# A change to a kernel

A Trainium2 kernel in Tile. Each change is traced through the code before it is run; then its result is given, and at the end why.

## The inputs

From the reference program:

~~~python
D_MODEL = 2048
BATCH = 1
SEQ = 256
DEPTH = 1
GRID_W = 64
CTX_LEN = 256
EPS = 1e-6
ATT_HEADS = 16
ATT_KV_HEADS = 4
ATT_GROUP = ATT_HEADS // ATT_KV_HEADS
ATT_HEAD_DIM = 128
ATT_WIDTH = ATT_HEADS * ATT_HEAD_DIM
ATT_KV_WIDTH = ATT_KV_HEADS * ATT_HEAD_DIM
WINDOW = 128
Q_BLOCK = 128
ROPE_BASE = 10000.0
HG_HEADS = 16
HG_EXPAND = 128
HG_HEAD_V = 128
HG_FDIM = HG_HEADS * HG_EXPAND
HG_VDIM = HG_HEADS * HG_HEAD_V
CHUNK = 64
LB_REST_INIT = 1.5
N_BRANCH = 2
OFF_ATT_Q = 0
OFF_ATT_K = OFF_ATT_Q + ATT_WIDTH
OFF_ATT_V = OFF_ATT_K + ATT_KV_WIDTH
OFF_ATT_G = OFF_ATT_V + ATT_KV_WIDTH
OFF_HG_Q = OFF_ATT_G + ATT_WIDTH
OFF_HG_FF = OFF_HG_Q + HG_FDIM
OFF_HG_FB = OFF_HG_FF + HG_FDIM
OFF_HG_I = OFF_HG_FB + HG_FDIM
OFF_HG_G = OFF_HG_I + HG_VDIM
OFF_MERGE = OFF_HG_G + HG_VDIM
IN_COLS = OFF_MERGE + N_BRANCH * D_MODEL
kernel_name = 'hybrid_hgrn2_swa_sink_block'
_drawn_inputs = setup_inputs
def setup_inputs(seed: int = 0) -> dict:
    key = jax.random.key(seed)
    ks = jax.random.split(key, 17)
    f32 = jnp.float32
    nrm = lambda k, shape: jax.random.normal(k, shape, dtype=f32)
    return {
        'x': nrm(ks[0], (BATCH, SEQ, D_MODEL)),
        'c': nrm(ks[1], (BATCH, D_MODEL)),
        'ctx': nrm(ks[2], (BATCH, CTX_LEN, D_MODEL)),
        'c_ctx': nrm(ks[3], (D_MODEL,)),
        'w_ada': nrm(ks[4], (DEPTH, D_MODEL, 3 * D_MODEL)) * (0.5 * D_MODEL ** -0.5),
        'b_ada': nrm(ks[5], (DEPTH, 3 * D_MODEL)) * 0.02,
        'norm_gain': 1.0 + 0.02 * nrm(ks[6], (DEPTH, D_MODEL)),
        'w_in': nrm(ks[7], (DEPTH, D_MODEL, IN_COLS)) * D_MODEL ** -0.5,
        'b_merge': nrm(ks[8], (DEPTH, N_BRANCH, D_MODEL)) * 0.02,
        'lb_logits_fwd': (0.1 * nrm(ks[9], (DEPTH + 1, HG_FDIM))).at[-1].add(LB_REST_INIT),
        'lb_logits_bwd': (0.1 * nrm(ks[10], (DEPTH + 1, HG_FDIM))).at[-1].add(LB_REST_INIT),
        'hgrn_norm_gain': 1.0 + 0.02 * nrm(ks[11], (DEPTH, HG_VDIM)),
        'w_o_hgrn': nrm(ks[12], (DEPTH, HG_VDIM, D_MODEL)) * HG_VDIM ** -0.5,
        'sink_logits': nrm(ks[13], (DEPTH, ATT_HEADS)) * 0.5,
        'w_o_attn': nrm(ks[14], (DEPTH, ATT_WIDTH, D_MODEL)) * ATT_WIDTH ** -0.5,
        'w_out': nrm(ks[15], (DEPTH, D_MODEL, D_MODEL)) * D_MODEL ** -0.5,
        'final_norm_gain': 1.0 + 0.02 * nrm(ks[16], (D_MODEL,)),
    }
def setup_inputs(seed=0):
    import zlib
    import numpy as np
    out = dict(_drawn_inputs(seed))
    spreads = {}
    factors = {'ctx': 6.502,
     'c_ctx': 3.121,
     'b_ada': 5.965,
     'norm_gain': 8.0,
     'b_merge': 21.596,
     'lb_logits_fwd': 2.936,
     'lb_logits_bwd': 2.984,
     'hgrn_norm_gain': 39.943,
     'sink_logits': 8.0,
     'final_norm_gain': 8.418}
    for name, (base, spread) in spreads.items():
        noise = np.random.default_rng([zlib.crc32(name.encode()), seed]).standard_normal(out[name].shape)
        drawn = base * np.exp(spread * noise) if base else spread * noise
        out[name] = jnp.asarray(drawn.astype(out[name].dtype))
    for name, factor in factors.items():
        out[name] = (out[name] * factor).astype(out[name].dtype)
    return out
~~~

## The kernel

This version passes the check below. Parts that the changes do not touch are left out, as marked.

~~~python
from contextlib import ExitStack
import concourse.bass as bass
import concourse.tile as tile
from concourse import mybir
from concourse._compat import with_exitstack
F32 = mybir.dt.float32
F32R = mybir.dt.float32r
U8 = mybir.dt.uint8
AF = mybir.ActivationFunctionType
ALU = mybir.AluOpType
PSUM = bass.MemoryType.PSUM
P = 128
D = 2048
T = 256
KT = D // P
HD = 128
EPS = 1e-6
NEG = -3.0e38
PRIO = 100000
C_Q, C_K, C_V, C_G = 0, 2048, 2560, 3072
C_HQ, C_FF, C_FB, C_HI, C_HG = 5120, 7168, 9216, 11264, 13312
C_MA, C_MB = 15360, 17408
K_ID = 0
K_COS = 128
K_SIN = K_COS + 2 * HD
K_TRI = K_SIN + 2 * HD
K_END = K_TRI + 2 * P
LEVELS = (1, 2, 4, 8, 16)
@with_exitstack
def block_kernel(ctx: ExitStack, tc: tile.TileContext, x, c, cx, c_ctx, w_ada, b_ada, norm_gain, w_in,
# ... lines 31 to 33 left out
    def pl(name, bufs=1, **kw):
        return tc.tile_pool(name=name, bufs=bufs, **kw)
    few = ctx.enter_context(pl("few", side="right"))
    fp = ctx.enter_context(pl("fp", side="right"))
    pad = ctx.enter_context(pl("pad"))
    base = ctx.enter_context(pl("base"))
    wp = ctx.enter_context(pl("wp"))
    pj = ctx.enter_context(pl("pj", 4, space=PSUM))
    ps = ctx.enter_context(pl("ps", 1, space=PSUM))
    dram = ctx.enter_context(pl("dram", space=bass.MemoryType.DRAM))
    def row_bcast(src, n):
        return bass.AP(src.tensor, src.offset, [[0, P], [1, n]])
    def wload(w, row0, nk, col0, ncol, rp=None):
        raw = (rp or wp).tile([P, 1024], F32, tag="raw", name="raw", bufs=8 if rp else 5)
        rv = raw[:, : len(col0) * nk * ncol].rearrange("p (g k c) -> p g k c", g=len(col0), k=nk)
        for g, co in enumerate(col0):
            nc.sync.dma_start(rv[:, g], w[row0: row0 + nk * P, co: co + ncol].rearrange("(k p) c -> p k c", p=P))
        return raw, rv
    last_lo = [None]
    def wchunk(w, row0, nk, col0, ncol):
        cl = col0 if isinstance(col0, tuple) else (col0,)
        raw, rv = wload(w, row0, nk, cl, ncol)
        h = wp.tile([P, 1024], F32R, tag="wh", name="wh", bufs=3)
        lo = wp.tile([P, 1024], F32R, tag="wl", name="wl", bufs=3)
        n = len(cl) * nk * ncol
        with tc.high_priority(PRIO):
            act.activation(h[:, :n], raw[:, :n], AF.Copy)
            last_lo[0] = dve.tensor_tensor(lo[:, :n], raw[:, :n], h[:, :n].bitcast(F32), op=ALU.subtract).ins
        parts = [(h[:, g * nk * ncol: (g + 1) * nk * ncol].rearrange("p (k c) -> p k c", k=nk),
                  lo[:, g * nk * ncol: (g + 1) * nk * ncol].rearrange("p (k c) -> p k c", k=nk)) for g in range(len(cl))]
        return parts if isinstance(col0, tuple) else parts[0]
    def mm3(o, s, m, first, last):
        pe.matmul(o, s[0], m[0], start=first, stop=False)
        pe.matmul(o, s[0], m[1], start=False, stop=False)
        pe.matmul(o, s[1], m[0], start=False, stop=last)
    def mm_high_first(parts):
        for o, s, m, first, _ in parts:
            pe.matmul(o, s[0], m[0], start=first, stop=False)
            pe.matmul(o, s[1], m[0], start=False, stop=False)
        for o, s, m, _, last in parts:
            pe.matmul(o, s[0], m[1], start=False, stop=last)
    def bank(name="pj"):
        return pj.tile([P, 512], F32, tag="pj", name=name)
    def proj_tok_g(w, col0, src, toks):
        banks = [bank() for _ in toks]
        for k0 in range(0, KT, 2):
            h, lo = wchunk(w, k0 * P, 2, col0, 512)
            mm_high_first([(banks[i], src(k0 + j, t), (h[:, j, :], lo[:, j, :]), k0 + j == 0, k0 + j == KT - 1)
                           for j in range(2) for i, t in enumerate(toks)])
            yield len(toks) * 6 * 512
        return banks
    def result(g):
        while True:
            try:
                next(g)
            except StopIteration as e:
                return e.value
    def proj_tok(*a):
        return result(proj_tok_g(*a))
    def proj_col_chunk(banks, ch, k0, ntok, nk=4, j0=0):
        h, lo = ch
        for i in range(2):
            cs = slice(i * P, (i + 1) * P)
            for j in range(j0, j0 + nk):
                kt = k0 + j
                mm3(banks[i][:, :ntok], (h[:, j, cs], lo[:, j, cs]), (xH[:, kt, :ntok], xL[:, kt, :ntok]),
                    kt == 0, kt == KT - 1)
    def proj_col_g(w, col0):
        banks = [bank() for _ in range(2)]
        for k0 in range(0, KT, 4):
            proj_col_chunk(banks, wchunk(w, k0 * P, 4, col0, 256), k0, 512)
            yield 24 * 512
        return banks
    def proj_col_x_g(w, col0):
        banks = [bank() for _ in range(2)]
        for k0 in range(0, KT, 4):
            h, lo = wchunk(w, k0 * P, 4, col0, 256)
            parts = [(banks[i], slice(i * P, (i + 1) * P), j) for j in range(4) for i in range(2)]
            for o, cs_, j in parts:
                pe.matmul(o.rearrange("p (a t) -> p a t", a=2), h[:, j, cs_], xHL[:, :, k0 + j, :T],
                          start=k0 + j == 0, stop=False)
            for o, cs_, j in parts:
                pe.matmul(o[:, :T], lo[:, j, cs_], xH[:, k0 + j, :T], start=False, stop=k0 + j == KT - 1)
            yield 24 * T
        return banks
    def halves_sum(bank_, tag, bufs):
        o = base.tile([P, 512], F32, tag=tag, name="hsum", bufs=bufs)
        act.activation(o[:, :T], bank_[:, T:], AF.Copy)
        dve.tensor_tensor(o[:, :T], bank_[:, :T], o[:, :T], op=ALU.add)
        return o[:, :T]
    cs = few.tile([P, K_END], F32, name="cs")
    ident = cs[:, K_ID: K_ID + P]
    mk = pad.tile([P, len(LEVELS), 32], U8, name="mk")
    crow = pad.tile([48, P], F32, name="crow")
    pad.tile([P, 88], F32, name="space0")
    mhalf = pad.tile([P, 8], F32, name="mhalf")
    pool.memset(mhalf, -0.5)
    xHL = base.tile([P, 2, KT, 512], F32R, tag="xHL", name="xHL")
    xH, xL = xHL[:, 0], xHL[:, 1]
    cols = pad.tile([P, P], F32, name="cols")
    lbc = pad.tile([P, 4, 16], F32, name="lbc")
    turn = [0]
    def alt():
        turn[0] ^= 1
        return f"al{turn[0] + 1}"
    def rstd_of(ss, n, rs):
        w = ss.shape[1]
        pool.tensor_scalar(rs, ss, 1.0 / n, EPS, op0=ALU.mult, op1=ALU.add)
        pool.tensor_tensor(rs, rs, mhalf[:, :w], op=ALU.pow)
    def x_st(kt, t):
        sl = slice(t * P, (t + 1) * P)
        return xH[:, kt, sl], xL[:, kt, sl]
    def gate_chunk(acc, g, k0):
        cc = cg[:, k0: k0 + 1]
        if k0 == 0:
            dve.tensor_scalar(acc, wg, cc, None, op0=ALU.mult)
        else:
            dve.scalar_tensor_tensor(acc, wg, cc, acc, op0=ALU.mult, op1=ALU.add)
    def gate_end(acc, g):
        tq = ps.tile([P, 512], F32, tag="o" if g == 2 else "tp", name="tqg")
        for q in range(4):
            pe.transpose(tq[:, q * P: (q + 1) * P], acc[:, q * P: (q + 1) * P], ident)
        red = pad.tile([P, 4], F32, tag="redg", name="redg")
        dve.tensor_reduce(red, tq.rearrange("p (q k) -> p q k", q=4), mybir.AxisListType.X, ALU.add)
        gv = gcol[:, 4 * g: 4 * g + 4]
        dve.tensor_tensor(gv, red, gv, op=ALU.add)
    def forget(banks, d, h0, F):
        for i in range(2):
            sg = base.tile([P, 512], F32, tag="sm", name="sg", bufs=3)
            act.activation(sg, banks[i], AF.Sigmoid)
            dve.tensor_scalar(F[:, i, :], sg, lbc[:, 2 + d, h0 + i: h0 + i + 1],
                              lbc[:, d, h0 + i: h0 + i + 1], op0=ALU.mult, op1=ALU.add)
    cg = pad.tile([P, KT], F32, name="cg")
    gcol = few.tile([P, KT], F32, name="gcol")
    few.tile([P, 16], F32, name="space1")
    gate_rows = dram.tile([KT, P], F32, name="gate_rows")
    F_dr = [[dram.tile([P, 1024], F32, name=f"F{d}_{n}") for n in range(8)] for d in range(2)]
    v_dr = [[dram.tile([P, 1024], F32, name=f"v{g}_{t}") for t in range(2)] for g in range(4)]
    hg_dr = [dram.tile([P, 1024], F32, name=f"hg{g}") for g in range(4)]
    ma_dr = [dram.tile([P, 1024], F32, name=f"ma{n}") for n in range(4)]
    mb_dr = [dram.tile([P, 1024], F32, name=f"mb{n}") for n in range(4)]
    kv_dr = [[dram.tile([P, 1024], F32, name=f"kv{i}_{t}") for t in range(2)] for i in range(2)]
    qr_dr = [dram.tile([P, 1024], F32, name=f"qr{j}") for j in range(4)]
    q_dr = [[dram.tile([P, 1024], F32, name=f"q{j}_{z}") for z in range(2)] for j in range(4)]
    ag_dr = [dram.tile([P, 1024], F32, name=f"ag{j}") for j in range(4)]
    FIRST = (("F0", 2), ("F1", 1), ("F0", 2))
    with pl("st", reuse_waits="tile") as st:
        acc0 = fp.tile([P, 2, 512], F32, tag="acc", name="acc0")
        cT = acc0[:, 1, :].rearrange("p (k r) -> p k r", r=32)
        mod = st.tile([P, 2, KT, 2], F32, name="mod")
        rows = st.tile([48, P], F32, name="rows")
        rows2 = st.tile([80, P], F32, name="rows2")
        csig = st.tile([32, P], F32, name="csig")
        ssx = st.tile([P, 4], F32, name="ssx")
        ssy = st.tile([P, 4, 4], F32, name="ssy")
        rsx = st.tile([P, 4], F32, name="rsx")
        st.tile([P, 32], F32, name="space")
        X = st.tile([P, 4, D], F32, name="X")
        rv = lambda a: a.rearrange("(r p) -> r p", p=P)
        with tc.high_priority(3 * PRIO):
# ... lines 194 to 201 left out
            tp = ps.tile([P, 512], F32, tag="tp", name="tp")
# ... lines 203 to 209 left out
        tp = ps.tile([P, 512], F32, tag="tp", name="tp")
# ... lines 211 to 213 left out
        dgx = base.tile([P, 512], F32, tag="bb", name="dgx", bufs=2)
        ones = base.tile([P, 512], F32, tag="bb", name="onesx", bufs=2)[:, :P]
        pool.memset(ones, 1.0)
        rsb = acc0[:, 0, :]
        def turn_x(i):
            for n in range(4):
                junk = base.tile([P, 512], F32, tag="sm", name="junk", bufs=3)
# ... lines 221 to 239 left out
        def spread_rs():
            pr_ = ps.tile([P, 512], F32, tag="al2", name="prs")
            pe.matmul(pr_, ones, dgx, start=True, stop=True)
            with tc.high_priority(2 * PRIO):
                act.activation(rsb, pr_, AF.Copy)
        def modulation(k, n):
            w = n * P
            pa = ps.tile([P, 512], F32, tag="al1", name="pa")
            for k0 in range(0, KT, 4):
                rv_ = st.tile([P, 2, 4, 256], F32, tag="raw", name="raw", bufs=4)[:, :, :, :w]
# ... lines 250 to 256 left out
            part = base.tile([P, 512], F32, tag="bb", name="part", bufs=2)
# ... lines 258 to 263 left out
            tq = ps.tile([P, 512], F32, tag="tp", name="tq")
            for q in range(2 * n):
                pe.transpose(tq[:, q * P: (q + 1) * P], part[:, q * P: (q + 1) * P], ident)
            red = st.tile([P, 4, 2], F32, tag="red", name="red", bufs=2)
# ... lines 268 to 275 left out
        def halves(t):
            return [t[:, i * T: (i + 1) * T].rearrange("p (a t) -> p a t", a=2) for i in range(2)]
        rsh = halves(rsb)
        def modulate(kt, between=None, behind=None):
            xm = base.tile([P, 512], F32, tag="sm", name="xm", bufs=3)
# ... lines 281 to 296 left out
        def bounds():
            tb = ps.tile([P, 512], F32, tag="tp", name="tp")
# ... lines 299 to 301 left out
            lm = st.tile([P, 2, 16], F32, name="lm")
            le = st.tile([P, 2, 2, 16], F32, name="le")
# ... lines 304 to 311 left out
        def first_loads(u, k, n):
            raws[u] = [wload(w_in, k * P, n, (co,), nc_)[0][:, : n * nc_] for co, nc_ in ((C_FF, 512), (C_FB, 256))]
        def first_highs(u, n):
            tg, nb = FIRST[u % 3]
            f = [wp.tile([P, 1024], F32R, tag=tg_, name=tg_, bufs=3)[:, : n * 512] for tg_ in ("wh", "wl")]
            qt = fp.tile([P, 2, 512], F32R, tag=tg, name="wq", bufs=nb)
            q = [qt[:, r, : n * 256] for r in range(2)]
            for hl, raw in zip((f, q), raws[u]):
                act.activation(hl[0], raw, AF.Copy)
            fv = [a.rearrange("p (k c) -> p k c", k=n) for a in f]
            chunks[u] = [[a[:, :, :256] for a in fv], [a.rearrange("p (k c) -> p k c", k=n) for a in q],
                         [a[:, :, 256:] for a in fv]]
            return [lambda hl=hl, raw=raw: dve.tensor_tensor(hl[1], raw, hl[0].bitcast(F32), op=ALU.subtract)
                    for hl, raw in zip((f, q), raws[u])]
# ... lines 326 to 334 left out
                def with_low(b):
                    for o, hw, lw in parts[b]:
                        pe.matmul(o, hw, xL[:, kt, :], start=False, stop=last)
# ... lines 338 to 353 left out
        def take(g, n):
            for _ in range(n):
                next(g, None)
        def rest(n):
            idle = ps.tile([P, 512], F32, tag="tp", name="idle")
            for q in range(n):
                pe.transpose(idle[:, (q % 4) * P: (q % 4 + 1) * P], ident, ident)
        UNITS = [(k, 2) for k in range(0, KT, 2)]
# ... lines 362 to 368 left out
        with tc.manual_schedule(engines={mybir.EngineType.PE, mybir.EngineType.SP, mybir.EngineType.Activation,
# ... lines 370 to 381 left out
            first = [(bank(), bank()), (bank(), bank()),
                     tuple(ps.tile([P, 512], F32, tag=tg, name="pf") for tg in ("o", "al2"))]
            plan = {0: 2, 2: 3, 3: 9}
            for u, (k, n) in enumerate(UNITS):
# ... lines 386 to 394 left out
                for i, _ in enumerate(first_pieces(first, u, k, n)):
                    take(after, plan.get(i, 0))
                    if i == 3 and u + 1 < len(UNITS):
                        first_loads(u + 1, *UNITS[u + 1])
        with tc.manual_schedule(engines={mybir.EngineType.PE, mybir.EngineType.SP}):
            for b, (d, h0) in enumerate(((0, 0), (1, 0), (0, 2))):
                tg, nb = FIRST[b]
                ff = fp.tile([P, 2, 512], F32, tag=tg, name="ff", bufs=nb)
# ... lines 403 to 406 left out
        mkf = wp.tile([P, 1024], F32, tag="raw", name="mkf", bufs=5)[:, : 32 * len(LEVELS)]
# ... lines 408 to 410 left out
    def bank8():
        i = turn8[0] % 8
        turn8[0] += 1
        return bank() if i < 4 else ps.tile([P, 512], F32, tag=("tp", "o", "al1", "al2")[i - 4], name="pm")
    def half(a, h):
        return a.rearrange("p (a h t) -> p a h t", a=2, h=2)[:, :, h, :]
    def pairs_of(a):
        return a.rearrange("p (a t) -> p a t", a=2)
    def run(g):
        for _ in g:
            pass
    def output_gate(g):
        bg = yield from proj_tok_g(w_in, C_HG + 512 * g, x_st, range(2))
        for t in range(2):
            sg = base.tile([P, 512], F32, tag="sm", name="sgg", bufs=3)
            act.activation(sg, bg[t], AF.Sigmoid)
            dve.tensor_tensor(sg, bg[t], sg, op=ALU.mult)
            nc.gpsimd.dma_start(hg_dr[g][:, t * 512: (t + 1) * 512], sg)
    def gates():
        def fetch(g, k0):
            nc.gpsimd.dma_start(wg, w_ada[k0 * P: (k0 + 1) * P, 4096 + 512 * g: 4608 + 512 * g])
        fetch(0, 0)
        yield
        for g in range(4):
            for k0 in range(KT):
                gate_chunk(accT[:, 0, :], g, k0)
                if (g, k0) != (3, KT - 1):
                    fetch(g + (k0 + 1) // KT, (k0 + 1) % KT)
                yield
            gate_end(accT[:, 0, :], g)
        yield
        tg = ps.tile([P, 512], F32, tag="tp", name="tgr")
        pe.transpose(tg[:KT, :P], gcol, ident)
        grow_ = base.tile([P, 512], F32, tag="sm", name="grow", bufs=3)
        act.activation(grow_[:KT, :P], tg[:KT, :P], AF.Copy)
        nc.gpsimd.dma_start(gate_rows, grow_[:KT, :P])
    with pl("sp", reuse_waits="tile") as sp:
        S = sp.tile([P, 2, 4, 8, T], F32R, name="S")
        t_at = [0]
        def tmp():
            t_at[0] ^= 1
            return sp.tile([P, 1024], F32, tag="T", name="T") if t_at[0] else \
                fp.tile([P, 1024], F32, tag="acc", name="T")
        def token_sums(g):
            def a(h, kh):
                return [X[:, 8 * kh + 4 * g: 8 * kh + 4 * g + 4, :].rearrange("p k (a h t) -> p k a h t", a=2, h=2)
                        [:, :, :, h, :].bitcast(F32) for X in (xH, xL)]
            def v(t):
                return t.rearrange("p (k a t) -> p k a t", k=4, a=2)
            def put(i, t):
                ks = slice(4 * g, 4 * g + 4)
                dst = [S[:, z, i, ks, :].rearrange("p k t -> p (k t)") for z in range(2)]
                act.activation(dst[0], t, AF.Copy)
                dve.tensor_tensor(dst[1], t, dst[0].bitcast(F32), op=ALU.subtract)
            def step(out, x_, y_, op):
                dve.tensor_tensor(out, x_, y_, op=op)
# ... lines 467 to 479 left out
        def sums(i):
            return lambda k: S[:, :, i, k, :].rearrange("p z (a t) -> p z a t", a=2)
        def sides(h, kh):
            return lambda k: xHL[:, :, 8 * kh + k, :].rearrange("p z (a h t) -> p z a h t", a=2, h=2)[:, :, :, h, :]
        ORDER = ((0, "b11", sides(0, 0)), (1, "t1", sums(0)), (2, "t2", sums(1)), (3, "b22", sums(3)),
                 (4, "t3", sums(2)), (5, "b21", sides(0, 1)), (6, "t4", sides(1, 1)))
        def combos(b):
            def sub(o, x_, y_):
                with tc.high_priority(PRIO):
                    dve.tensor_tensor(o, x_, y_, op=ALU.subtract)
# ... lines 490 to 501 left out
        def two(src):
            h = wp.tile([P, 1024], F32R, tag="wh", name="wh", bufs=3)
            lo = wp.tile([P, 1024], F32R, tag="wl", name="wl", bufs=3)
            with tc.high_priority(PRIO):
                act.activation(h, src, AF.Copy)
                dve.tensor_tensor(lo, src, h.bitcast(F32), op=ALU.subtract)
            return h, lo
        def quad_col(d, h0):
# ... lines 510 to 514 left out
            sg = [base.tile([P, 512], F32, tag="sm", name="sg", bufs=3) for _ in range(2)]
            s15 = fp.tile([P, 2, 512], F32, tag="F1", name="s15")
            su = None
            def joined(m, s, dst):
                dve.tensor_tensor(s, m, s, op=ALU.add)
                dve.tensor_tensor(dst, pairs_of(s[:, :T]), pairs_of(s[:, T:]), op=ALU.add)
            for (i, _, mv), src in zip(ORDER, combos(b)):
# ... lines 522 to 529 left out
                with tc.high_priority(2 * PRIO):
                    if i < 2:
                        act.activation(s15[:, i, :], m_[i], AF.Copy)
                    elif i == 2:
                        su = base.tile([P, 512], F32, tag="bb", name="su", bufs=2)
# ... lines 535 to 544 left out
            F = fp.tile([P, 2, 512], F32, tag="F0", name="F0", bufs=2)
# ... lines 546 to 550 left out
        def quad_tok(col0, dst):
            m_ = [None] * 7
            out = [fp.tile([P, 2, 512], F32, tag="F0", name="vo", bufs=2) for _ in range(2)]
            sn = {}
            def add(o, x_, y_):
                dve.tensor_tensor(o, x_, y_, op=ALU.add)
            def done_with(i):
                def place(t, c):
                    return out[t][:, :, c * T: (c + 1) * T]
                with tc.high_priority(2 * PRIO):
                    if i < 2:
                        sn[i] = base.tile([P, 512], F32, tag="sm", name="sn", bufs=3)
                        act.activation(sn[i], m_[i], AF.Copy)
                    elif i == 2:
                        sn[2] = base.tile([P, 512], F32, tag="bb", name="sn", bufs=2)
                        add(sn[2], m_[2], sn[0])
                    elif i == 3:
                        sn[3] = base.tile([P, 512], F32, tag="bb", name="sn", bufs=2)
                        add(sn[3], sn[2], sn[1])
                        add(place(0, 1), pairs_of(m_[3]), pairs_of(sn[3]))
                    elif i == 4:
                        add(sn[2], m_[4], sn[2])
                        add(place(1, 1), pairs_of(sn[2]), pairs_of(sn[1]))
                    elif i == 5:
                        add(place(0, 0), pairs_of(m_[5]), pairs_of(sn[0]))
                    else:
                        add(place(1, 0), pairs_of(m_[6]), pairs_of(sn[2]))
            for s in range(2):
                b = {n: wload(w_in, 1024 * (n[0] == "2") + 512 * s, 4, (col0 + T * (n[1] == "2"),), T)[0]
                     for n in ("11", "12", "22", "21")}
                for (i, _, st_), src in zip(ORDER, combos(b)):
                    h, lo = [a.rearrange("p (k c) -> p k c", k=4) for a in two(src)]
                    if s == 0:
                        m_[i] = bank8()
                    st4 = [(k, z) for k in range(4) for z in range(2)]
                    for k, z in st4:
                        o = m_[i][:, z * T: (z + 1) * T]
                        sh, sl = [st_(4 * s + k)[:, a, z, :] for a in range(2)]
                        pe.matmul(o, sh, h[:, k, :], start=s == 0 and k == 0 and z == 0, stop=False,
                                  skip_group_check=True)
                        pe.matmul(o, sl, h[:, k, :], start=False, stop=False, skip_group_check=True)
                    for k, z in st4:
                        o = m_[i][:, z * T: (z + 1) * T]
                        pe.matmul(o, st_(4 * s + k)[:, 0, z, :], lo[:, k, :], start=False,
                                  stop=s == 1 and k == 3 and z == 1, skip_group_check=True)
                    if s == 1:
                        done_with(i)
            for t in range(2):
                nc.gpsimd.dma_start(dst[t], out[t].rearrange("p a c -> p (a c)"))
        with tc.manual_schedule(engines={mybir.EngineType.PE}):
            bv0 = proj_tok(w_in, C_HI, x_st, range(4))
            for g in range(2):
                token_sums(g)
            for t in range(2):
                vo = fp.tile([P, 2, 512], F32, tag="F0", name="vo", bufs=2)
                with tc.high_priority(2 * PRIO):
                    act.activation(vo[:, 0, :], bv0[t], AF.Copy)
                    dve.tensor_copy(vo[:, 1, :], bv0[2 + t])
                nc.gpsimd.dma_start(v_dr[0][t], vo.rearrange("p a c -> p (a c)"))
            run(output_gate(0))
            for g in range(1, 4):
# ... lines 612 to 618 left out
    def bias_row(row, n, late=None):
        bb = base.tile([P, 512], F32, tag="bb", name="bb", bufs=2)
        if late is not None:
            pool.tensor_copy(bb[:, 0:1], late)
        nc.gpsimd.dma_start(bb, row_bcast(b_merge[row: row + 1, n * 512: (n + 1) * 512], 512))
        return bb
    hp = ctx.enter_context(pl("hg", reuse_waits="tile"))
    bH = hp.tile([P, KT, T], F32R, name="bH")
    bL = hp.tile([P, KT, T], F32R, name="bL")
    zero = few.tile([P, 1], F32, name="zero")
    pool.memset(zero, 0.0)
    zeros = zero.to_broadcast([P, T])
    def ctx_decay(F, ds):
        rev = lambda a: bass.AP(a.tensor, a.offset + T - 2, [list(a.ap[0]), [-1, T - 1]])
        for d in ds:
            e = base.tile([P, 512], F32, tag="sm", name="e", bufs=3).rearrange("p (h t) -> p h t", h=2)
            for i in range(2):
                if d == 0:
                    pool.memset(e[:, i, T - 1: T], 1.0)
                    dve.tensor_tensor_scan(rev(e[:, i, 0: T - 1]), rev(F[0][:, i, T + 1: 512]), zeros[:, : T - 1], 1.0,
                                           ALU.mult, ALU.add)
                else:
                    pool.memset(e[:, i, 0:1], 1.0)
                    dve.tensor_tensor_scan(e[:, i, 1:T], F[1][:, i, T: 511], zeros[:, : T - 1], 1.0, ALU.mult, ALU.add)
            dve.scalar_tensor_tensor(F[d][:, :, T:], F[d][:, :, T:], -1.0, e, op0=ALU.add, op1=ALU.mult)
    def pair(g, p, F, banks_q):
        h0 = 4 * g + 2 * p
        v, vc = vv[:, 0], vv[:, 1]
        A = hp.tile([P, 4, 512], F32, tag="A", name="A")
        X2 = hp.tile([P, 2048], F32, tag="X2", name="X2")
        E = [F[d][:, :, T:] for d in range(2)]
        qk = hp.tile([P, 2, 512], F32, tag="qk", name="qk")
        qT, ksum = qk[:, 0, :], qk[:, 1, :]
        Kmt = hp.tile([P, 2, 512], F32, tag="Km", name="Kmt")
        def v3(ap):
            return ap.rearrange("p (h t) -> p h t", h=2)
# ... lines 655 to 666 left out
        def mix(a0, da, t0, nt, b):
            return bass.AP(Af.tensor, Af.offset + a0 * 512 + t0,
                           [pst, [2 * b, nt // (2 * b)], [da * 512 + b, 2], [1, b]])
# ... lines 670 to 672 left out
        def copies(b):
            for slots, a in ((kslot, 0), (qslot, 1)):
                if b in slots:
                    dst, src = slots[b], mix(a, 3 - 2 * a, 0, 512, b)
                    if len(dst.shape) == 3:
                        for h in range(2):
                            act.activation(dst[:, h].rearrange("p (n two b) -> p n two b", two=2, b=b),
                                           mix(a, 3 - 2 * a, h * T, T, b), AF.Copy)
                    else:
                        act.activation(dst.rearrange("p (n two b) -> p n two b", two=2, b=b), src, AF.Copy)
        def cut(slot, t0, n):
            return slot[:, t0 // T, t0 % T: t0 % T + n] if len(slot.shape) == 3 else slot[:, t0: t0 + n]
        def level(al, c0, b):
            n = 64 if b == 64 else 32
            for a in range(4):
                for g in range(4):
# ... lines 689 to 699 left out
                    pe.matmul(o, ky, mv, start=True, stop=True, tile_position=(0, 32 * g))
        def keep(al, c0, b):
            if b == 64:
                for c in range(2):
# ... lines 704 to 713 left out
        def spread():
            for g in range(4):
                rows = slice(32 * g, 32 * g + 32)
                for z in range(2):
                    c0 = 32 * (g ^ z)
                    act.activation(AT[rows, 0:4, c0: c0 + 32], near[rows, :, 32 * z: 32 * z + 32], AF.Copy)
# ... lines 720 to 742 left out
        AT = X2[:, :512].rearrange("p (a t) -> p a t", a=4)
        near = X2[:, 512:768].rearrange("p (a b) -> p a b", a=4)
        TT = X2[:, 1024:]
        def al_bank():
            return ps.tile([P, 512], F32, tag=alt(), name="al")
        wT = X2[:, 1024:].rearrange("p (a s) -> p a s", a=8)
        for d in range(2):
            tw = ps.tile([P, 512], F32, tag=alt(), name="tw")
# ... lines 751 to 760 left out
        so = hp.tile([P, 2, 512], F32, tag="so", name="so")
        qslot[64] = so[:, 1]
        S = so[:, 0, :].rearrange("p (d h v) -> p d h v", d=2, h=2)
        sb = ps.tile([P, 512], F32, tag="o", name="sb")
# ... lines 765 to 787 left out
        for al, c0, b in ((a3, 0, 8), (a3, P, 16), (a3, 2 * P, 32), (a4, 0, 64)):
            level(al, c0, b)
        kt = ps.tile([P, 512], F32, tag="o", name="kt")
# ... lines 791 to 794 left out
        KT = Kmt[:, 0, :]
        act.activation(KT, kt, AF.Copy)
        for al, c0, b in ((a3, 0, 8), (a3, P, 16), (a3, 2 * P, 32), (a4, 0, 64)):
# ... lines 798 to 813 left out
        ob = ps.tile([P, 2, 2, HD], F32, tag="o", name="ob")
# ... lines 815 to 823 left out
        srs = few.tile([P, 8], F32, tag="ss", name="ss", bufs=2)
# ... lines 825 to 835 left out
        def turned():
            to = ps.tile([P, 2, 2, HD], F32, tag="tp", name="to")
            for i in range(2):
                for t in range(2):
                    pe.transpose(to[:, i, t, :], ot[:, t, i, :], ident)
            for i in range(2):
                h = h0 + i
                gc = cols[:, 112 + h: 113 + h]
                tv = to[:, i].rearrange("p t v -> p (t v)")
                act.activation(bH[:, h, :], tv, AF.Copy, scale=gc)
                dve.scalar_tensor_tensor(bL[:, h, :], tv, gc, bH[:, h, :].bitcast(F32), op0=ALU.mult, op1=ALU.subtract)
        done[:] = [turned]
    done = []
    STEP = 24 * 512
# ... lines 850 to 864 left out
    def load_values(g, p):
        cl = slice(p * T, (p + 1) * T)
        for z in (1, 0):
            for t in range(2):
                nc.gpsimd.dma_start(vv[:, z, t, :], v_dr[g][t].rearrange("p (a c) -> p a c", a=2)[:, z, cl])
        nc.gpsimd.dma_start(hg, hg_dr[g].rearrange("p (t c) -> p t c", t=2)[:, :, cl])
    def merge_out(row, n):
        bb = bias_row(row, n)
        bm = yield from proj_tok_g(w_in, (C_MA, C_MB)[row] + n * 512, x_st, range(2))
        for t in range(2):
            sg = base.tile([P, 512], F32, tag="sm", name="sgm", bufs=3)
            dve.tensor_tensor(sg, bm[t], bb, op=ALU.add)
            act.activation(sg, sg, AF.Sigmoid)
            nc.scalar.dma_start((ma_dr, mb_dr)[row][n][:, t * 512: (t + 1) * 512], sg)
    def rope(dst, src, t):
        cos = cs[:, K_COS + t * HD: K_COS + (t + 1) * HD].unsqueeze(1).unsqueeze(1).to_broadcast([P, 2, 2, HD])
        dve.tensor_tensor(dst, src.rearrange("p (r h d) -> p r h d", r=2, h=2), cos, op=ALU.mult)
        tmp = base.tile([P, 4, 2, 2, 32], F32, tag="bb", name="rt", bufs=2)
        sv = src.rearrange("p (h a s d) -> p h a s d", h=4, a=2, s=2)
        sn = cs[:, K_SIN + t * HD: K_SIN + (t + 1) * HD].rearrange("p (a s d) -> p a s d", a=2, s=2)
        for s in range(2):
            dve.tensor_tensor(tmp[:, :, :, s, :], sv[:, :, :, 1 - s, :],
                              sn[:, :, s, :].unsqueeze(1).to_broadcast([P, 4, 2, 32]), op=ALU.mult)
        tf = tmp.rearrange("p (r h) a s d -> p r h (a s d)", r=2)
        dve.tensor_tensor(dst, dst, tf, op=ALU.add)
    XH, XL = xH[:, :, T:], xL[:, :, T:]
    def split(dh, dl, src, **kw):
        act.activation(dh, src, AF.Copy, **kw)
        dve.tensor_tensor(dl, src, dh.bitcast(F32), op=ALU.subtract)
    tasks, task = [], [None]
    def tasks_on():
        if task[0]:
            task[0]()
        task[0] = tasks.pop(0)() if tasks else None
    def turn_tile(src, dst, scale=1.0):
        tk = ps.tile([P, 512], F32, tag="tp", name="tkt")
        for j in range(4):
            pe.transpose(tk[:, j * P: (j + 1) * P], src[:, j * HD: (j + 1) * HD], ident)
        tk = tk.rearrange("p (r c) -> p r c", r=dst[0].shape[1])
        act.activation(dst[0], tk, AF.Copy, scale=scale)
        dve.scalar_tensor_tensor(dst[1], tk, scale, dst[0].bitcast(F32), op0=ALU.mult, op1=ALU.subtract)
    def attn_keys(z, t):
        def fetch():
            kr = base.tile([P, 512], F32, tag="sm", name="kr", bufs=3)
            nc.gpsimd.dma_start(kr, kv_dr[0][t][:, z * 512: (z + 1) * 512])
            if z == 0:
                kx, kr = kr, base.tile([P, 512], F32, tag="sm", name="kx", bufs=3)
                rope(kr.rearrange("p (r h d) -> p r h d", r=2, h=2), kx, t)
            return lambda: turn_tile(kr, [X[:, z: 8: 2, t * P: (t + 1) * P] for X in (XH, XL)])
        return fetch
    def attn_values():
        for t in range(4):
            vr = base.tile([P, 512], F32, tag="sm", name="vr", bufs=3)
            nc.gpsimd.dma_start(vr, kv_dr[1][t % 2][:, (t // 2) * 512: (t // 2 + 1) * 512])
            rows = slice(8 + 2 * t, 10 + 2 * t)
            split(XH[:, rows, :], XL[:, rows, :], vr.rearrange("p (r c) -> p r c", r=2))
            yield
    def attn_queries(j):
        def fetch(t):
            qr = base.tile([P, 512], F32, tag="sm", name="qr", bufs=3)
            nc.gpsimd.dma_start(qr, qr_dr[j][:, t * 512: (t + 1) * 512])
            def then():
                q = [XL[:, 8 + 4 * z + 2 * t: 10 + 4 * z + 2 * t, :] for z in range(2)]
                turn_tile(qr, q, HD ** -0.5)
                for z in range(2):
                    nc.gpsimd.dma_start(q_dr[j][z][:, t * 512: (t + 1) * 512].rearrange("p (r c) -> p r c", r=2),
                                        q[z].bitcast(F32))
            return then
        bq = yield from proj_tok_g(w_in, C_Q + 512 * j, x_st, range(2))
        for t in range(2):
            qr = base.tile([P, 512], F32, tag="sm", name="qr", bufs=3)
            rope(qr.rearrange("p (r h d) -> p r h d", r=2, h=2), bq[t], t)
            nc.gpsimd.dma_start(qr_dr[j][:, t * 512: (t + 1) * 512], qr)
            tasks.append(lambda t=t: fetch(t))
    def attn_gates(j):
        for hf in range(2):
            bg = yield from proj_col_x_g(w_in, C_G + 512 * j + 256 * hf)
            for i, b in enumerate(bg):
                gs = halves_sum(b, "bb", 2)
                sg = base.tile([P, 512], F32, tag="sm", name="sga", bufs=3)[:, :T]
                act.activation(sg, gs, AF.Sigmoid)
                dve.tensor_tensor(sg, sg, gs, op=ALU.mult)
                c0 = (2 * hf + i) * T
                nc.gpsimd.dma_start(ag_dr[j][:, c0: c0 + T], sg)
    def load_forgets(n):
        F = [None, None]
        for d in range(2):
            F[d] = fp.tile([P, 2, 512], F32, tag=f"F{d}", name=f"F{d}", bufs=2 - d)
            nc.gpsimd.dma_start(F[d].rearrange("p i t -> p (i t)"), F_dr[d][n])
            yield
        for d in range(2):
            ctx_decay(F, (d,))
            yield
        return F
    def side_work():
        values = attn_values()
        tasks.extend(attn_keys(z, t) for z in range(2) for t in range(2))
        blocks = (output_gate(1), merge_out(0, 0), output_gate(2), attn_queries(0), merge_out(0, 1), output_gate(3),
                  attn_queries(1), merge_out(0, 2), attn_gates(0), merge_out(0, 3), attn_queries(2), merge_out(1, 0),
                  attn_gates(1), merge_out(1, 1), attn_queries(3), merge_out(1, 2), attn_gates(2), merge_out(1, 3),
                  attn_gates(3))
        for n, g in enumerate(blocks):
            for k, got in enumerate(g):
                yield got
                if n > 16 and k % 2:
                    next(values, None)
            yield 0
    side = side_work()
    SIDE = (20, 20, 20, 20, 20, 20, 20, 31)
    def inputs(n, res):
        units, F, at = 0, None, [2.5, 5, 6.5, 8]
        steps = load_forgets(n + 1) if n < 7 else iter(())
        for i in range(SIDE[n]):
            if i in (7, 10, 13, 16):
                tasks_on()
            got = next(side, None)
            if got is None:
                break
            units += got
            if at and units >= at[0] * STEP:
                at.pop(0)
                next(steps, None)
            yield got
        if n < 7:
            F = result(steps)
            res[:] = [F, (yield from proj_col_x_g(w_in, C_HQ + 2 * (n + 1) * HD))]
        else:
            run(side)
    def with_gates(filler):
        for got in filler:
            count[0] += got
            if count[0] >= 1.25 * STEP:
                count[0] -= 1.25 * STEP
                with tc.issue_after(last_lo[0]):
                    next(gate, None)
            yield got
    y = [None] * 4
    with tc.manual_schedule(engines={mybir.EngineType.PE}):
        accT = fp.tile([P, 2, 512], F32, tag="acc", name="acc")
        gate, count = gates(), [0]
        vv = hp.tile([P, 2, 2, T], F32, tag="v", name="v")
        hgw = hp.tile([P, 2, 512], F32, tag="gate", name="hgw")
# ... lines 1007 to 1017 left out
    def b_st(kt, t):
        sl = slice(t * P, (t + 1) * P)
        return bH[:, kt, sl], bL[:, kt, sl]
    merged = []
    def part_a(n):
        by = yield from proj_tok_g(w_oh, n * 512, b_st, range(2))
        merged.extend((n, t, by[t]) for t in range(2))
    run(gate)
    def k_mov(j):
        return XH[:, 2 * j: 2 * j + 2, :], XL[:, 2 * j: 2 * j + 2, :]
    def v_st(kt, j):
        r, co = 8 + 2 * kt + j // 2, (j % 2) * HD
        return XH[:, r, co: co + HD], XL[:, r, co: co + HD]
    sgb = {}
    Q_TAGS = (("v", "qk"), ("gate", "so"))
    G_TAGS = ((hp, "Km"), (fp, "acc"))
    def gt_tile(j, shape, name):
        po, tg = G_TAGS[j % 2]
        return po.tile(shape, F32, tag=tg, name=name)
    at = hp
    with tc.manual_schedule(engines={mybir.EngineType.PE}):
        sk = few.tile([P, 16], F32, name="sk")
        pool.tensor_copy(sk[:, 0:1], gcol[:, 0:1])
        nc.gpsimd.dma_start(sk, row_bcast(sink, 16))
        def load_queries(j, st):
            st["q"] = [at.tile([P, 2, 4, P], F32R, tag=tg, name="qTa") for tg in Q_TAGS[j % 2]]
            for z in range(2):
                nc.gpsimd.dma_start(st["q"][z].rearrange("p a h t -> p (a h t)"), q_dr[j][z])
        def load_gates(j, st):
            st["g"] = gt_tile(j, [P, 4, T], "ga")
            nc.gpsimd.dma_start(st["g"].rearrange("p h t -> p (h t)"), ag_dr[j])
        def attend(sts):
            prs, pTs = {}, {}
            def scores(n):
                j, t, i = n // 8, n // 4 % 2, n % 4
                h = 4 * j + i
                sc = ps.tile([P, 512], F32, tag=alt(), name="sc")
# ... lines 1055 to 1057 left out
                mx = few.tile([P, 4], F32, tag="mx", name="mx", bufs=4)
# ... lines 1059 to 1062 left out
                pr = base.tile([P, 512], F32, tag=tg, name="pr", bufs=nb)
# ... lines 1064 to 1069 left out
            def turned(n):
                i = n % 4
                if i == 0:
                    pTs[n // 4] = [at.tile([P, 4, 4, P], F32R, tag=tg, name="pT") for tg in ("A", "X2")]
                pT = pTs[n // 4]
                tk = ps.tile([P, 4, P], F32, tag="tp", name="tkp")
                for q in range(4):
                    pe.transpose(tk[:, q, :], prs[n][:, q * P: (q + 1) * P], ident)
                split(pT[0][:, :, i, :], pT[1][:, :, i, :], tk)
            def values(m):
                j, t = m // 2, m % 2
                pT = pTs[m]
                ob = ps.tile([P, 512], F32, tag="o", name="oba")
                for kt in range(4):
                    mm3(ob, v_st(kt, j), [X[:, kt].rearrange("p h t -> p (h t)") for X in pT], kt == 0, kt == 3)
                br = base.tile([P, 4, P], F32, tag="bb", name="br", bufs=2)
                dve.tensor_tensor(br, ob.rearrange("p (h t) -> p h t", h=4), sts[j]["g"][:, :, t * P: (t + 1) * P],
                                  op=ALU.mult)
                hs = slice(4 * j, 4 * j + 4)
                split(xH[:, hs, t * P: (t + 1) * P], xL[:, hs, t * P: (t + 1) * P], br)
# ... lines 1090 to 1106 left out
        def fill():
            for n in range(4):
                for k, _ in enumerate(part_a(n)):
                    yield
                    if merged and k in (1, 3):
                        merge()
            while merged:
                merge()
                yield
        def merge():
            n, t, b = merged.pop(0)
            with tc.issue_after(last_lo[0]):
                dve.tensor_tensor(y[n][:, t, :], b, y[n][:, t, :], op=ALU.mult)
# ... lines 1120 to 1123 left out
        def load_y(n):
            y[n] = hp.tile([P, 2, 512], F32, tag="qk", name="y") if n == 3 else \
                fp.tile([P, 2, 512], F32, tag="F0" if n < 2 else "F1", name="y", bufs=2 if n < 2 else 1)
            nc.gpsimd.dma_start(y[n].rearrange("p t c -> p (t c)"), ma_dr[n])
# ... lines 1128 to 1134 left out
    xv = [at.tile([P, D], F32, tag=tg, name="xv") for tg in ("A", "X2")]
    fg = [at.tile([P, 1024], F32, tag="v", name="fg"), None]
    gt = [at.tile([P, 1024], F32, tag=tg, name="gt") for tg in Q_TAGS[1]]
# ... lines 1138 to 1142 left out
    def part_b(n):
        by = proj_tok(w_oa, n * 512, x_st, range(2))
        for t in range(2):
            yt = base.tile([P, 512], F32, tag="sm", name="yt", bufs=3)
            dve.tensor_tensor(yt, by[t], sgb[n][:, t, :], op=ALU.mult)
            dve.tensor_tensor(y[n][:, t, :], y[n][:, t, :], yt, op=ALU.add)
        tks = [ps.tile([P, 4, P], F32, tag=tg, name="tky") for tg in ("tp", "o")]
# ... lines 1150 to 1156 left out
    def load_merge(n):
        sgb[n] = gt_tile(n, [P, 2, 512], "sgb")
        nc.gpsimd.dma_start(sgb[n].rearrange("p t c -> p (t c)"), mb_dr[n])
# ... lines 1160 to 1164 left out
    def y_st(kt, t):
        sl = slice(t * P, (t + 1) * P)
        return XH[:, kt, sl], XL[:, kt, sl]
    fin = few.tile([P, 16], F32, name="fin")
    ssf = fin[:, :10].rearrange("p (t n) -> p t n", t=2)
    rsf = fin[:, 10:12]
    def settle(t, bo, c0, width, slot):
        cl = slice(c0, c0 + width)
        ch = slice(c0 % 1024, c0 % 1024 + width)
        ht = base.tile([P, 512], F32, tag="bb", name="ht", bufs=2)[:, :width]
        dve.tensor_tensor(ht, bo, gt[c0 // 1024][:, ch], op=ALU.mult)
        dve.tensor_tensor(xv[t][:, cl], xv[t][:, cl], ht, op=ALU.add)
        sq = base.tile([P, 512], F32, tag="sm", name="fsq", bufs=3)[:, :width]
        act.activation(sq, xv[t][:, cl], AF.Square, accum_out=ssf[:, t, slot: slot + 1])
        dve.tensor_tensor(xv[t][:, cl], xv[t][:, cl], fg[c0 // 1024][:, ch], op=ALU.mult)
    lw = [fp.tile([P, 4, 256], F32, tag=tg, name="lw", bufs=nb) for tg, nb in FIRST] + \
        [fp.tile([P, 4, 256], F32, tag="acc", name="lw")]
    fg[1] = at.tile([P, 1024], F32, tag="qk", name="fg")
# ... lines 1183 to 1186 left out
    def last_weights(i):
        ks = slice(4 * i, 4 * i + 4)
        dve.tensor_tensor(lw[i], lw[i], gt[1][:, 768:].unsqueeze(1).to_broadcast([P, 4, 256]), op=ALU.mult)
        split(bH[:, ks, :], bL[:, ks, :], lw[i])
# ... lines 1191 to 1211 left out
    for t in range(2):
# ... lines 1213 to 1216 left out
        with tc.high_priority(PRIO):
# ... lines 1218 to 1220 left out
            sq = base.tile([P, 512], F32, tag="sm", name="fsq", bufs=3)[:, :256]
# ... lines 1222 to 1224 left out
        for c0, c1, on_act in ((0, 512, True), (512, 1024, False), (1024, 1536, True), (1536, D, False)):
# ... lines 1226 to 1255 left out
def kernel(**inputs):
# ... lines 1257 to 1261 left out
    ins = {
        "x": a["x"][0], "c": a["c"], "ctx": a["ctx"][0], "c_ctx": a["c_ctx"], "w_ada": a["w_ada"][0],
        "b_ada": a["b_ada"][0], "norm_gain": a["norm_gain"][0], "w_in": a["w_in"][0], "b_merge": a["b_merge"][0],
        "lb_logits_fwd": a["lb_logits_fwd"], "lb_logits_bwd": a["lb_logits_bwd"],
        "hgrn_norm_gain": a["hgrn_norm_gain"][0], "w_o_hgrn": a["w_o_hgrn"][0], "sink_logits": a["sink_logits"],
        "w_o_attn": a["w_o_attn"][0], "w_out": a["w_out"][0], "final_norm_gain": a["final_norm_gain"],
# ... lines 1268 to 1271 left out
    for name, v in ins.items():
        v = np.ascontiguousarray(v)
        arrays[f"in_{name}_dram"] = v
        args.append(nc.dram_tensor(f"in_{name}_dram", v.shape, mybir.dt.from_np(v.dtype), kind="ExternalInput").ap())
    args.append(nc.dram_tensor("out_0_dram", (T, D), F32, kind="ExternalOutput").ap())
# ... lines 1277 to 1281 left out
~~~

## The check

Each version is built for the chip and then run in the instruction-level simulator with its race detector on. The run must end, and the outputs must be finite and agree with the reference within bounds. A version can fail by a data race, a semaphore race, a deadlock, NaN or inf, wrong values, a read of memory that it has not written, or a refusal by the build. The simulator fills memory that was never written with NaN and refuses most reads of bytes that still belong to an earlier tile. Tile gives a tile its slot at its first write; tiles of one tag take their slots in the order in which the code first writes them, while other ready work may be reordered; a deadlock over slots is found when the kernel is built. The race detector takes semaphore waits and drains, with what follows from them, as order. Queue order serves between TensorE's matmuls and transposes, except in the row-tile case below; on another engine it does not order a compute instruction's write after an earlier compute instruction's read, whatever the distance. It also counts as data races, when nothing orders them, two engines on one PSUM bank and 32-partition quadrant, reads included; two matmuls from different row tiles of one tiling mode into one bank and quadrant; and two Pool instructions in which different Q7 cores both read or both write the same 16 partitions, the cores being counted from each operand's start partition. A wait on an engine's compute instruction covers its earlier compute instructions. Most reads of SBUF or PSUM bytes last written under another tensor's name are refused, padding included.

## Change 1, to the kernel above

~~~diff
--- before.py
+++ after.py
@@ -49,7 +49,12 @@
         for g, co in enumerate(col0):
             nc.sync.dma_start(rv[:, g], w[row0: row0 + nk * P, co: co + ncol].rearrange("(k p) c -> p k c", p=P))
         return raw, rv
-    last_lo = [None]
+    last_hi, last_lo = [None], [None]
+    def behind_chunk():
+        both = ExitStack()
+        both.enter_context(tc.issue_after(last_hi[0]))
+        both.enter_context(tc.issue_after(last_lo[0]))
+        return both
     def wchunk(w, row0, nk, col0, ncol):
         cl = col0 if isinstance(col0, tuple) else (col0,)
         raw, rv = wload(w, row0, nk, cl, ncol)
@@ -57,7 +62,7 @@
         lo = wp.tile([P, 1024], F32R, tag="wl", name="wl", bufs=3)
         n = len(cl) * nk * ncol
         with tc.high_priority(PRIO):
-            act.activation(h[:, :n], raw[:, :n], AF.Copy)
+            last_hi[0] = act.activation(h[:, :n], raw[:, :n], AF.Copy).ins
             last_lo[0] = dve.tensor_tensor(lo[:, :n], raw[:, :n], h[:, :n].bitcast(F32), op=ALU.subtract).ins
         parts = [(h[:, g * nk * ncol: (g + 1) * nk * ncol].rearrange("p (k c) -> p k c", k=nk),
                   lo[:, g * nk * ncol: (g + 1) * nk * ncol].rearrange("p (k c) -> p k c", k=nk)) for g in range(len(cl))]
@@ -419,13 +424,17 @@
     def run(g):
         for _ in g:
             pass
+    outs = []
+    def send():
+        while outs:
+            nc.scalar.dma_start(*outs.pop(0))
     def output_gate(g):
         bg = yield from proj_tok_g(w_in, C_HG + 512 * g, x_st, range(2))
         for t in range(2):
             sg = base.tile([P, 512], F32, tag="sm", name="sgg", bufs=3)
             act.activation(sg, bg[t], AF.Sigmoid)
             dve.tensor_tensor(sg, bg[t], sg, op=ALU.mult)
-            nc.gpsimd.dma_start(hg_dr[g][:, t * 512: (t + 1) * 512], sg)
+            outs.append((hg_dr[g][:, t * 512: (t + 1) * 512], sg))
     def gates():
         def fetch(g, k0):
             nc.gpsimd.dma_start(wg, w_ada[k0 * P: (k0 + 1) * P, 4096 + 512 * g: 4608 + 512 * g])
@@ -608,6 +617,7 @@
                     dve.tensor_copy(vo[:, 1, :], bv0[2 + t])
                 nc.gpsimd.dma_start(v_dr[0][t], vo.rearrange("p a c -> p (a c)"))
             run(output_gate(0))
+            send()
             for g in range(1, 4):
                 quad_tok(C_HI + 512 * g, v_dr[g])
             for i, co in enumerate((C_K, C_V)):
@@ -893,9 +903,7 @@
         dve.tensor_tensor(dl, src, dh.bitcast(F32), op=ALU.subtract)
     tasks, task = [], [None]
     def tasks_on():
-        if task[0]:
-            task[0]()
-        task[0] = tasks.pop(0)() if tasks else None
+        task[0] = (task[0]() if task[0] else None) or (tasks.pop(0)() if tasks else None)
     def turn_tile(src, dst, scale=1.0):
         tk = ps.tile([P, 512], F32, tag="tp", name="tkt")
         for j in range(4):
@@ -907,17 +915,24 @@
         def fetch():
             kr = base.tile([P, 512], F32, tag="sm", name="kr", bufs=3)
             nc.gpsimd.dma_start(kr, kv_dr[0][t][:, z * 512: (z + 1) * 512])
-            if z == 0:
-                kx, kr = kr, base.tile([P, 512], F32, tag="sm", name="kx", bufs=3)
-                rope(kr.rearrange("p (r h d) -> p r h d", r=2, h=2), kx, t)
-            return lambda: turn_tile(kr, [X[:, z: 8: 2, t * P: (t + 1) * P] for X in (XH, XL)])
+            dst = [X[:, z: 8: 2, t * P: (t + 1) * P] for X in (XH, XL)]
+            if z:
+                return lambda: turn_tile(kr, dst)
+            def rotate():
+                kx = base.tile([P, 512], F32, tag="sm", name="kx", bufs=3)
+                with behind_chunk():
+                    rope(kx.rearrange("p (r h d) -> p r h d", r=2, h=2), kr, t)
+                return lambda: turn_tile(kx, dst)
+            return rotate
         return fetch
     def attn_values():
         for t in range(4):
             vr = base.tile([P, 512], F32, tag="sm", name="vr", bufs=3)
             nc.gpsimd.dma_start(vr, kv_dr[1][t % 2][:, (t // 2) * 512: (t // 2 + 1) * 512])
+            yield
             rows = slice(8 + 2 * t, 10 + 2 * t)
-            split(XH[:, rows, :], XL[:, rows, :], vr.rearrange("p (r c) -> p r c", r=2))
+            with behind_chunk():
+                split(XH[:, rows, :], XL[:, rows, :], vr.rearrange("p (r c) -> p r c", r=2))
             yield
     def attn_queries(j):
         def fetch(t):
@@ -934,18 +949,24 @@
         for t in range(2):
             qr = base.tile([P, 512], F32, tag="sm", name="qr", bufs=3)
             rope(qr.rearrange("p (r h d) -> p r h d", r=2, h=2), bq[t], t)
-            nc.gpsimd.dma_start(qr_dr[j][:, t * 512: (t + 1) * 512], qr)
+            outs.append((qr_dr[j][:, t * 512: (t + 1) * 512], qr))
             tasks.append(lambda t=t: fetch(t))
     def attn_gates(j):
         for hf in range(2):
-            bg = yield from proj_col_x_g(w_in, C_G + 512 * j + 256 * hf)
+            cols_ = proj_col_x_g(w_in, C_G + 512 * j + 256 * hf)
+            for k in range(4):
+                yield next(cols_)
+                if k == 0 and outs:
+                    with behind_chunk():
+                        send()
+            bg = result(cols_)
             for i, b in enumerate(bg):
                 gs = halves_sum(b, "bb", 2)
                 sg = base.tile([P, 512], F32, tag="sm", name="sga", bufs=3)[:, :T]
                 act.activation(sg, gs, AF.Sigmoid)
                 dve.tensor_tensor(sg, sg, gs, op=ALU.mult)
                 c0 = (2 * hf + i) * T
-                nc.gpsimd.dma_start(ag_dr[j][:, c0: c0 + T], sg)
+                outs.append((ag_dr[j][:, c0: c0 + T], sg))
     def load_forgets(n):
         F = [None, None]
         for d in range(2):
@@ -953,11 +974,12 @@
             nc.gpsimd.dma_start(F[d].rearrange("p i t -> p (i t)"), F_dr[d][n])
             yield
         for d in range(2):
-            ctx_decay(F, (d,))
+            with behind_chunk() if last_lo[0] else ExitStack():
+                ctx_decay(F, (d,))
             yield
         return F
     def side_work():
-        values = attn_values()
+        values, NB = attn_values(), 19
         tasks.extend(attn_keys(z, t) for z in range(2) for t in range(2))
         blocks = (output_gate(1), merge_out(0, 0), output_gate(2), attn_queries(0), merge_out(0, 1), output_gate(3),
                   attn_queries(1), merge_out(0, 2), attn_gates(0), merge_out(0, 3), attn_queries(2), merge_out(1, 0),
@@ -966,7 +988,10 @@
         for n, g in enumerate(blocks):
             for k, got in enumerate(g):
                 yield got
-                if n > 16 and k % 2:
+                if outs and k == 0:
+                    with behind_chunk():
+                        send()
+                if n > NB - 3:
                     next(values, None)
             yield 0
     side = side_work()
~~~

### Trace

1. Hunks in order.
 - `last_hi` and `behind_chunk` add order edges behind the newest chunk's Activation and DVE instructions.
 - `wchunk` records the `h` copy in `last_hi`.
 - `outs`/`send` queue (DRAM, SBUF) pairs and later issue them with `nc.scalar.dma_start`.
 - `output_gate` defers its `hg_dr` store of `sg` (tag "sm", 3 slots); `send()` follows `run(output_gate(0))`.
 - `tasks_on` lets a task return a further task.
 - `attn_keys` splits into fetch, rotate, turn. `attn_values` gets a yield between load and split.
 - `attn_queries` defers the `qr_dr` store. `attn_gates` unrolls its generator and defers the `ag_dr` store.
 - `load_forgets` puts `ctx_decay` behind a chunk. `side_work` sends after item k == 0 and steps `values` at each item for n > 16.

2. Is `behind_chunk` usable at each call? `ExitStack` is imported. `last_hi[0]` and `last_lo[0]` are set together in `wchunk`, which `proj_tok(w_in, C_HI, ...)` runs long before side work. Closed by `last_hi[0] = act.activation(...).ins`.

3. Does the `attn_gates` unrolling still return the banks? `proj_col_x_g` yields for k0 = 0, 4, 8, 12, four times. After four `next(cols_)`, `result(cols_)` resumes it once and catches StopIteration with `banks`. The item count stays 8 per block. Closed.

4. Item counting. Each token block yields 8 times (`range(0, KT, 2)`), and each gate block 2 × 4 = 8; `yield 0` adds one, so 9 per block. Nineteen blocks give 171, which equals 7 × 20 + 31 in `SIDE`. So global item s of block n runs from 9n to 9n + 8, and for pair p the local i is s − 20p. The weave lines are left out, but they only consume what `inputs` yields; i and s advance together inside `inputs`.

5. "sm" slots, first trips. `tasks_on` at s = 7 fetches `kr`. Item 8 finishes `output_gate(1)`: `sg` twice, queued. At s = 10 `tasks_on` runs `rotate`, which wants `kx`, a fourth "sm" tile, before `send()` is traced. Deadlock? The stores of the two `sg` tiles wait on their own DVE products and, in Activation order, on the `h` copy of item 9's chunk. None of these needs `kx`. The transposes that read `kx` come at s = 13, behind the matmuls in the manual TensorE order. The DVE is not manually ordered, so `kx` can take a slot after a store. The printed lines show no cycle here.

6. Key tasks with the new `tasks_on`, by hand:
 - s = 7: fetch K(0,0). s = 10: rotate. s = 13: turn, fetch K(0,1). s = 16: rotate.
 - s = 27: turn, fetch K(1,0). s = 30: turn, fetch K(1,1). s = 33: turn, and `tasks` is empty, so `task[0]` is None.
 `turn_tile` returns None, so `or` goes on to the next pop. The phases work.

7. Is the `qr_dr` store traced before its load? `attn_queries(0)` is block 3, items 27 to 35. The code after its last chunk runs while item 35 is computed: rope into `qr`, `outs.append((qr_dr[j]..., qr))`, `tasks.append(lambda t=t: fetch(t))`. Then comes `yield 0`. Nothing is sent there.
 The next send is in `side_work`: `yield got` comes first and `if outs and k == 0` runs only on resumption. Block 4's k = 0 is item 36, so the send occurs at the start of computing item 37.

8. Where does the next `tasks_on` fall? s = 36 in pair 1 is i = 16, which is in `(7, 10, 13, 16)`. `tasks_on()` stands before `got = next(side, None)`. `task[0]` is None from step 6 and `tasks` holds the two query fetches, so it pops Q0 t = 0 at once.
 `fetch(0)` issues `nc.gpsimd.dma_start(qr, qr_dr[j][:, t * 512: ...])` with j = 0. The store to `qr_dr[0]` is still in `outs`. No earlier line writes `qr_dr[0]`; it is declared once and written only through this deferred store.

9. Can dependency tracking repair this? Dependencies follow the order in which code accesses the tile. The load is traced first, so the later store becomes a write after a read, and the load precedes it. Nothing makes the load wait for the store. In the old code the store was issued directly before the task was appended, so the load was always later.

10. Other query blocks. The danger is a `tasks_on` at s = 9n + 9 or 9n + 10.
 - n = 6: 63, 64; events are at 56 and 67, clear.
 - n = 10: 99, 100; events at 96 and 107, clear.
 - n = 14: 135, 136; 136 in pair 6 is i = 16, a hit. `tasks_on` precedes the `next(side)` that sends. The queue is empty by then, since Q2's two tasks take 107, 110 and 113. So `qr_dr[3]` is also read before its store.

11. Other deferred stores. `hg_dr[1]` is queued at item 8 and sent at item 10, in pair 0; `load_values(g, p)` for g = 1 belongs to pair 2. `ag_dr[3]` has its hf = 0 part sent at k = 4 of the last block. Its hf = 1 part is queued during item 170 with no later block in `side_work`; whether a final `send()` stands in the omitted lines cannot be seen as a changed line, since the diff adds only the one after `output_gate(0)`, the one in `attn_gates` and the one in `side_work`. No call follows the last block, so `ag_dr[3][:, 512:]` is apparently never stored, while `load_gates(3, ...)` loads all of it. This is a third read of unwritten bytes.

12. `attn_values`: with n > 16, sixteen steps serve eight yields, and the first fetch at s = 154 follows Q3's last turn at s = 150. The scratch rows 8 to 15 of `XL` are then free by tracked order. Closed.

13. Weighing. The read of `qr_dr[0]` before any write is fixed by the tracing order and independent of schedule, and is met first. `qr_dr[3]` and the unsent tail of `ag_dr[3]` are of the same kind. The first failure expected is a read of memory never written; the builder refusing such a read of an unwritten tile is the lesser alternative.

Verdict before the run: it reads memory that it has not written, or goes out of bounds (chance of passing: 4 in 100).

### Result

The version produced NaN or inf.

~~~text
NonfiniteError: qr0_131 has 65536 nan elements, 100%
~~~

## Trying a fix

Steps 7 to 9 found it: qr0_131 is qr_dr[0], whose [128, 512] half loaded by `fetch(0)` has exactly 65536 elements, all unwritten because the store still sat in `outs`. The patch also covers step 10's qr_dr[3] and step 11's unsent ag_dr[3] tail.

~~~diff
--- before.py
+++ after.py
@@ -937,4 +937,7 @@
     def attn_queries(j):
         def fetch(t):
+            if outs:
+                with behind_chunk():
+                    send()
             qr = base.tile([P, 512], F32, tag="sm", name="qr", bufs=3)
             nc.gpsimd.dma_start(qr, qr_dr[j][:, t * 512: (t + 1) * 512])
@@ -1048,4 +1051,5 @@
         by = yield from proj_tok_g(w_oh, n * 512, b_st, range(2))
         merged.extend((n, t, by[t]) for t in range(2))
+    send()
     run(gate)
     def k_mov(j):
~~~

A query fetch now traces any pending stores before its load, so the load depends on them at items 36 and 136; elsewhere `outs` is usually empty. The last `send()` precedes every `load_gates`. Remaining risk lies in the three "sm" slots, whose release now waits for those Activation stores, and in a fault that the NaN hid. The version already built with the longer deferrals, which favours a pass. Chance of passing: 83 in 100.

The patched version passed the check.

The pass confirms that `qr_dr[0]` is now stored before `fetch(0)` loads it; no run tested the two hunks apart, and the patched version was not run on a chip. The patch cures the fault. At item 36 it gives up one chunk of deferral. Queueing the task only once its store is sent would do too for the query stores; the tail of `ag_dr[3]` would still need the last `send()`. The last `send()` relies on left-out lines having run `side` to its end.

## Why change 1 failed

Dependencies follow the traced order: a load traced before the store to the same DRAM tile does not wait for it, and the store waits for the load instead. The original kernel issued the `qr_dr` store directly before `tasks.append`, so every fetch came after it.

A chip would be harmed: the code loads the queries before storing them, so stale DRAM would enter attention (not run).

The trace in hindsight. The cause was right, and steps 7 to 9 decided it: `tasks_on()` at item 36 pops the fetch while the store is in `outs`. Step 13 expected "a read of memory never written"; that is what happens, and the simulator reported it through its NaN fill. The result settles the doubt in step 13 about a refusal by the builder: the kernel built and ran. Step 4 rested on the weave lines left out, and step 11's placing of `load_values` on unprinted calls. Steps 10 and 11 also named `qr_dr[3]` at item 136 and `ag_dr[3][:, 512:]`, never sent. No run shows either. The patched version covers the first with the `send()` inside `fetch(t)` and the second with the `send()` before `run(gate)`.

To carry over. When a DRAM store is put in a queue to be issued later, check that the store is traced before the load that reads it back, either because the task with the load runs only after the queue is sent, or because that task sends the queue first. Check also that the last entries are sent at all.
